# A change to a kernel

A Trainium2 kernel in raw Bass. Each change is traced through the code before it is run; then its result is given, and at the end why.

## The inputs

From the reference program:

~~~python
D_MODEL = 1024
BATCH = 1
SEQ = 512
DEPTH = 1
D_INNER = D_MODEL
M_WIDTH = D_INNER // 2
M_HEADS = 4
M_HEAD_DIM = M_WIDTH // M_HEADS
H_WIDTH = D_INNER - M_WIDTH
H_GROUPS = 8
HYENA_ORDER = 2
N_DIR = 2
CHUNK = 128
FILTER_EMB = 33
FILTER_HIDDEN = 64
N_SIN = 3
DECAY_TARGET = 1e-2
FAST_DECAY_PCT = 0.3
SLOW_DECAY_PCT = 1.5
D_FF = 4 * D_MODEL
N_GATE = 2 * N_DIR * M_HEADS
EPS = 1e-6
OFF_MQ = 0
OFF_MK = OFF_MQ + M_WIDTH
OFF_HV = OFF_MK + M_WIDTH
OFF_HX1 = OFF_HV + H_WIDTH
OFF_HX2 = OFF_HX1 + H_WIDTH
N_CONV = OFF_HX2 + H_WIDTH
OFF_MV = N_CONV
OFF_MO = OFF_MV + M_WIDTH
OFF_GATE = OFF_MO + M_WIDTH
N_IN = OFF_GATE + N_GATE
CHUNK_2 = 64
HEAD_DIM = 64
POOL_WINDOWS = (2, 4, 8, 16)
POOL_WIDTH = D_MODEL // 4
POOL_GROUP = POOL_WIDTH // len(POOL_WINDOWS)
DSA_WIDTH = 3 * D_MODEL // 8
DSA_HEADS = DSA_WIDTH // HEAD_DIM
FOX_WIDTH = 3 * D_MODEL // 8
FOX_HEADS = FOX_WIDTH // HEAD_DIM
MIX_WIDTH = POOL_WIDTH + DSA_WIDTH + FOX_WIDTH
IDX_HEADS = 8
IDX_DIM = 32
def setup_inputs(seed=0):
    out = dict(first_inputs(seed))
    for name, value in second_inputs(seed + 1).items():
        if name != "x":
            out[name + "_2"] = value
    return out
def setup_inputs(seed=0):
    import zlib
    import numpy as np
    out = dict(_drawn_inputs(seed))
    spreads = {}
    factors = {'norm_g_2': 8.0, 'pool_scale_2': 4.036, 'fox_bf_2': 2.813, 'final_g_2': 2.805}
    for name, (base, spread) in spreads.items():
        noise = np.random.default_rng([zlib.crc32(name.encode()), seed]).standard_normal(out[name].shape)
        drawn = base * np.exp(spread * noise) if base else spread * noise
        out[name] = __import__('jax').numpy.asarray(drawn.astype(out[name].dtype))
    for name, factor in factors.items():
        out[name] = (out[name] * factor).astype(out[name].dtype)
    return out
~~~

## The kernel

This version passes the check below. Parts that the changes do not touch are left out, as marked.

~~~python
from contextlib import ExitStack
import numpy as np
import concourse.bass as bass
from concourse import mybir
F32 = mybir.dt.float32
F32R = mybir.dt.float32r
ALU = mybir.AluOpType
ACT = mybir.ActivationFunctionType
AX_X = mybir.AxisListType.X
P = 128
S = 512
NT = S // P
D = 1024
ND = D // P
# ... lines 15 to 23 left out
DFF = 4 * D
NFF = DFF // P
# ... lines 26 to 36 left out
GF = 32
# ... lines 38 to 46 left out
ROW_MLP_PRE = ROW_MIX_PRE + ND
ROW_MLSTM_W = ROW_MLP_PRE + ND
ROW_HYENA_W = ROW_MLSTM_W + MH
ROW_NORM2 = ROW_HYENA_W + MH
ROW_POOL = ROW_NORM2 + ND
N_ROWS = ROW_POOL + PW // P
def weight_groups():
    def ch(n0, cols):
        return [(("cv", n0 + j), "ch", P * j, P) for j in range(cols // P)]
    def tok(name, c0, n):
        return [((name, t), f"tok{t}", c0, n) for t in range(NT)]
    def many(name, cols, c0=0):
        return [((name, j), "ch", c0 + P * j, P) for j in range(cols // P)]
    return {
# ... lines 61 to 65 left out
        "mv": ("w_in", OFF_MV, 512, tok("mv", 0, 512)),
        "mo": ("w_in", OFF_MO, 512, tok("mo", 0, 512)),
        "out0": ("w_out", 0, 512, tok("mx00", 0, 512)),
        "out1": ("w_out", 512, 512, tok("mx01", 0, 512)),
# ... lines 70 to 72 left out
        "fg": ("w_in_2", OFF_FG, AW + AH, tok("fg", 0, AW + AH)),
        "fv": ("w_in_2", OFF_FV, AW, tok("fv", 0, AW)),
        "dq": ("w_in_2", OFF_DQ, AW, many("dq", AW)),
        "dk": ("w_in_2", OFF_DK, AW, many("dk", AW)),
        "dv": ("w_in_2", OFF_DV, AW, tok("dv", 0, AW)),
        "dg": ("w_in_2", OFF_DG, AW, tok("dg", 0, AW)),
        "pool": ("w_in_2", 0, 512, many("pv", PW) + many("pg", PW, PW)),
        "fin0": ("w_out_2", 0, 512, tok("fx0", 0, 512)),
        "fin1": ("w_out_2", 512, 512, tok("fx1", 0, 512)),
    }
GROUPS = weight_groups()
GROUP_ORDER = ["hv", "hx1", "hx2", "mq", "mk", "mv", "mo", "out0", "out1", "index", "fq", "fk", "fg", "fv",
               "dq", "dk", "dv", "pool", "dg", "fin0", "fin1"]
K_ORDER = {"out0": (4, 5, 6, 7, 0, 1, 2, 3), "fin0": (0, 1, 6, 7, 2, 5, 3, 4)}
N_BEFORE = 9
UP = 4 * N_BEFORE
DOWN = UP + NFF
PIECE = {g: 4 * n + (2 * NFF if n >= N_BEFORE else 0) for n, g in enumerate(GROUP_ORDER)}
CHANNELS = {"out0": [("yT", j) for j in range(ND)],
# ... lines 92 to 96 left out
def psum_order():
    def group(g):
        return [name for name, *_ in GROUPS[g][3]]
    def turned(lo, hi):
        return [("cvT", n) for n in range(lo, hi)]
# ... lines 102 to 116 left out
    o += begin(3) + end(2) + [("yT", j) for j in range(MH, ND)] + end(3)
    o += group("out0") + [("yT", j) for j in range(MH)] + group("out1") + norm(1)
    o += [("ff1", f) for f in range(NFF)] + [("ff2", n) for n in range(2 * NT)]
# ... lines 120 to 133 left out
    o += [("mT", 2)] + group("fin1")
# ... lines 135 to 151 left out
def constants():
# ... lines 153 to 161 left out
    lo, hi = np.log(1e-2) / 1.5, np.log(1e-2) / 0.3
    deltas = np.abs(np.linspace(lo, hi, HALF, dtype=f32))
# ... lines 164 to 180 left out
    }
def build_program(nc, a, out):
    BANK = bank_table()
    with ExitStack() as ctx:
        def sb(name, shape, dtype=F32):
            return ctx.enter_context(nc.sbuf_tensor(name, shape, dtype))
        def sem(name):
            return ctx.enter_context(nc.semaphore(name))
        raw = sb("raw_weights", [P, 2, 2048])
        wh, wl = sb("weight_high", [P, 2, 1024], F32R), sb("weight_low", [P, 2, 1024], F32R)
        xh, xl = sb("x_high", [P, ND, S], F32R), sb("x_low", [P, ND, S], F32R)
        x = sb("x", [P, NT, D])
        masks = sb("masks", [P, 4, P])
        ident, cut_after, causal, chunk_bias = (masks[:, n, :] for n in range(4))
        colv = sb("colv", [P, N_ROWS])
        fcol = sb("fcol", [FHID, 6])
        row_bc = sb("row_bc", [P, D])
        rows_c = sb("rows_c", [ND2, S + ND2 + 2])
        chunk_reset = rows_c[:, 0:S]
        ident8 = rows_c[:, S:S + ND2]
        is_f, is_b = rows_c[:, S + ND2:S + ND2 + 1], rows_c[:, S + ND2 + 1:]
        gbias = sb("gbias", [ND2, 2])
        fbias = sb("fbias", [AH, 1])
        ones8 = sb("ones8", [ND2, P])
        one_col = sb("one_col", [P, 1])
        minus_half = sb("minus_half", [P, NT * HG])
        sumsq = sb("sumsq", [P, 6, 2, NT])
        rstd = sb("rstd", [P, 6, NT])
        sumsq_h, rstd_h = sb("sumsq_h", [P, NT * HG]), sb("rstd_h", [P, NT * HG])
        sumsq_m, rstd_m = sb("sumsq_m", [P, MH, NT]), sb("rstd_m", [P, MH, NT])
        gcol = sb("gcol", [P, 4, NT, ND2])
        decay = sb("decay", [P, ND2, NT])
        m_start = sb("m_start", [ND2, NT + 1])
        dec8 = sb("dec8", [ND2, NT])
        dblk = sb("dblk", [ND2, ND2, NT])
        den = sb("den", [P, 2, NT])
        gate_w = sb("gate_w", [P, ND, 16])
        gate_wh, gate_wl = sb("gate_high", [P, ND, GF + ND2], F32R), sb("gate_low", [P, ND, GF + ND2], F32R)
        iw = sb("iw", [P, NT, IH])
        fgate_tok = sb("fgate_tok", [P, NT, AH])
        top8 = sb("top8", [P, 8])
        smax = sb("smax", [P, 3, NT])
# ... lines 223 to 229 stand in the diff
            n = int(np.prod(shape))
            o = int(round(kb * 256))
            assert o + n <= main_kb * 256, (kb, shape)
            v = main[0:parts, o:o + n]
            if len(shape) == 2:
                v = v.rearrange("p (a b) -> p a b", b=shape[1])
            if len(shape) == 3:
                v = v.rearrange("p (a b c) -> p a b c", b=shape[1], c=shape[2])
            return v
        spec = [[at(16 * q + 8 * c, NT, S) for c in range(2)] for q in range(2)]
        dft_out = at(32, 2, NF, S)
        dft_in = at(40, 2, NT, S // 2)
        tap_sum = [at(48, NT, S), at(64, NT, S)]
        tap_dif = [at(56, NT, S), at(72, NT, S)]
        sig = [at(48, NT, S), at(56, NT, S), at(64, NT, S)]
        r_e, r_lf = (at(72 + 2 * n, S, parts=ND2) for n in range(2))
        wave_tmp = [at(76 + 2 * n, S) for n in range(2)]
        conv_buf = [at(80 + 2 * n, S) for n in range(8)]
        conv = {n: conv_buf[n % 8 if n >= 8 else (n + 4) % 8] for n in range(NCT)}
        proj = x[:, 0:2, :].rearrange("p a b -> p (a b)").rearrange("p (n c) -> p n c", n=4)
        kT, qT = at(80, MH, S), at(88, MH, S)
        r_den, r_in, r_w, r_m = (at(96 + 2 * n, S, parts=ND2) for n in range(4))
        wave = [at(96 + 2 * n, S) for n in range(2)]
        wave_minus = [[at(kb + 2 * n, S) for n in range(2)] for kb in (100, 108)]
        filt_w4, window, window_b = at(0, 2 * S * 2, parts=FHID), at(16, NT, S), at(24, S)
        hidden = at(26, S, parts=FHID)
        taps_b = [at(28 + 2 * n, S) for n in range(2)]
        sin_arg, sin_turn = at(48, S, parts=FHID), at(50, S, parts=FHID)
        zT = at(52, S, parts=EMB)
        filt_w = [at(54, FHID, parts=EMB), at(54.25, FHID, parts=FHID), at(54.5, FHID, parts=FHID)]
        colrows, frows = at(55, P, parts=N_ROWS), at(55.5, FHID, parts=6)
        xn_first = at(80, NT, D)
        turned = [at(96 + 2 * n, S) for n in range(4)]
        v1 = at(0, NT, MH * (P + 1)).rearrange("p t (h c) -> p t h c", h=MH)
        ktok = [at(52 + 2 * n, NT, P) for n in range(2)]
        kw = [[[at(kb + 1.5 * d + 0.5 * c, P) for c in range(3)] for d in range(2)] for kb in (104, 48)]
        wts = [[at(kb + 2 * d, NT, P) for d in range(2)] for kb in (8.25, 32)]
        state = [[at(kb + 1.75 * d, 3, P + 1) for d in range(2)] for kb in (12.25, 36)]
        inter = [at(kb, NT, P + 1) for kb in (16, 39.5)]
        nd = [at(kb, NT, P + 1) for kb in (18.25, 41.75)]
        hm = at(24, NT, HALF)
        o_gate = x[:, 0:2, :].rearrange("p a b -> p (a b)").rearrange("p (t c) -> p t c", t=NT)
        x_rows = x[0:ND2, 2:4, :].rearrange("p a b -> p (a b)").rearrange("p (t c) -> p t c", c=S)
        r_a, r_b, r_i, r_f = (x_rows[:, n, :] for n in range(4))
        sq_h, sq_m = at(96, NT, HALF), at(72, NT, HALF)
        act = at(0, NFF, S)
        xn_mlp = at(0, NT, D)
        mixed = at(80, NT, D)
        relu = [at(96 + 2 * n, S) for n in range(4)]
        junk = [at(kb, 4, 512) for kb in (56, 48, 48, 64, 64, 64)]
        iqT, ikT = at(0, 2, S), at(4, S)
        iw_T = at(48, S)[ID:ID + IH, :]
        score, work = at(6, 3, S), at(12, 3, S)
        rdot = [at(18 + 2 * n, S) for n in range(2)]
        qkT = {"fq": at(22, 3, S), "fk": at(28, 3, S), "dq": at(34, 3, S), "dk": at(40, 3, S)}
        vtok = {"f": at(46, NT, AW), "d": at(52, NT, AW)}
        gtok = {"f": at(58, NT, AW), "d": at(22, NT, AW)}
        otok = {"f": at(64, NT, AW), "d": at(46, NT, AW)}
        prob = [at(70 + 5 * n, 10 * P) for n in range(3)]
        probT = [at(85 + 5 * n, 10, P) for n in range(2)]
        nf_bc = [at(95 + 2 * n, S) for n in range(2)]
        f_f, f_a, f_n = (at(99 + 2 * n, S, parts=AH) for n in range(3))
        pvT, pgT = at(12, 2, S), at(16, 2, S)
        win = [at(28 + 2 * n, S) for n in range(3)] + [at(0, S)]
        inv_count = at(2, 2, S)
        pooled = [at(99 + 2 * n, S) for n in range(2)]
        def beside(*kbs):
            return [main_split[:, kb * 256:kb * 256 + 1024] for kb in kbs]
        SIDE = {PIECE["out1"]: beside(32, 36), PIECE["out1"] + 1: beside(40, 44),
# ... lines 299 to 305 stand in the diff
        raw_loaded = [sem(f"raw_loaded{n}") for n in range(2)]
        high_ready, split_ready = sem("high_ready"), sem("split_ready")
        piece_used = sem("piece_used")
        xh_ready, xl_ready = sem("xh_ready"), sem("xl_ready")
        act_high, act_split = sem("act_high"), sem("act_split")
        (ld_cols, ld_masks, ld_fcols, ld_filter, ld_filt_w4, ld_window, ld_dft, ld_rows, ld_gate, ld_fb, ld_mix_post,
         ld_mlp_post, ld_final, ld_pool, ld_count, stored) = (sem("ld_" + n) for n in (
             "cols masks fcols filter filt_w4 window dft rows gate fb mix_post mlp_post final pool count stored").split())
        dve_step, act_step, pool_step = sem("dve_step"), sem("act_step"), sem("pool_step")
        consts_set, v1_ones = sem("consts_set"), sem("v1_ones")
        ld_x = [sem(f"ld_x{t}") for t in range(NT)]
        sumsq_ready = [sem(f"sumsq_ready{s}") for s in range(6)]
        rstd_ready = [sem(f"rstd_ready{s}") for s in range(6)]
        rstd_h_ready, rstd_m_ready = sem("rstd_h_ready"), sem("rstd_m_ready")
        x_ready, xn_ready = sem("x_ready"), sem("xn_ready")
        sin_arg_ready, hidden_ready, taps_ready = (sem(n) for n in "sin_arg_ready hidden_ready taps_ready".split())
        conv_ready, q_ready, k_silu, k_ready = (sem(n) for n in "conv_ready q_ready k_silu k_ready".split())
        wave_used, minus_ready, mirror_ready, spec_ready, skip_ready, long_ready = (
            sem(n) for n in "wave_used minus_ready mirror_ready spec_ready skip_ready long_ready".split())
        gate_w_ready, gate_abs, softplus_ready, exp_args, exps_ready, rows_ready, dblk_ready = (
            sem(n) for n in "gate_w_ready gate_abs softplus_ready exp_args exps_ready rows_ready dblk_ready".split())
        kw_ready, first_state, p_ready, h_ready = (sem(n) for n in "kw_ready first_state p_ready h_ready".split())
        sq_h_ready, gsum_h_ready, yn_h_ready = (sem(n) for n in "sq_h_ready gsum_h_ready yn_h_ready".split())
        gated, sumsq_m_ready, yn_m_ready = sem("gated"), sem("sumsq_m_ready"), sem("yn_m_ready")
        act_ready = sem("act_ready")
        rdot_used = sem("rdot_used")
        sel_ready = sem("sel_ready")
        fgate_abs, fsoft_ready, nf_ready = sem("fgate_abs"), sem("fsoft_ready"), sem("nf_ready")
        smax_ready, prob_ready, og_ready = (sem(n) for n in "smax_ready prob_ready og_ready".split())
        win_ready, pool_w_ready = sem("win_ready"), sem("pool_w_ready")
        out_ready = sem("out_ready")
        def full(eng, name):
            b, k = BANK[name]
            eng.wait_ge(bank_full[b], k + 1)
            return ps[b]
        def free(ins, name):
            return ins.then_inc(bank_free[BANK[name][0]], 1)
        def taken(eng, name):
            b, k = BANK[name]
            eng.wait_ge(bank_free[b], k + 1)
        CONV = {n: (n - 8) % NCT + 1 for n in range(NCT)}
        def counts(n):
            if PIECE["out1"] <= n < DOWN or n >= PIECE["fin1"]:
                return False
            return n < DOWN + NFF - 4 if DOWN <= n < DOWN + NFF else n % 4 < 3
        counted = np.cumsum([counts(n) for n in range(4 * len(GROUP_ORDER) + 2 * NFF)]).tolist()
        def used(eng, n):
            if counts(n):
                eng.wait_ge(piece_used, counted[n])
            elif UP <= n < DOWN:
                full(eng, ("ff1", n - UP))
            elif DOWN <= n < DOWN + NFF:
                full(eng, ("ff2", 2 * NT - 1))
            else:
                g = [g for g in GROUP_ORDER if PIECE[g] <= n < PIECE[g] + 4][0]
                full(eng, GROUPS[g][3][-1][0])
        def place_free(eng, n):
            before = [m for m in range(n % 2, n, 2) if m not in SIDE]
            if n not in SIDE and before:
                used(eng, before[-1])
        def piece_shape(n):
            split = SIDE[n] if n in SIDE else [w[:, n % 2, :] for w in (wh, wl)]
            if UP <= n < DOWN + NFF:
                return raw[:, n // 2 % 2, n % 2 * D:(n % 2 + 1) * D], split
            cols = [GROUPS[g][2] for g in GROUP_ORDER if PIECE[g] <= n < PIECE[g] + 4][0]
            return (raw[:, n // 2 % 2, 0:4 * cols].rearrange("p (k c) -> p k c", k=4)[:, n % 2 * 2:n % 2 * 2 + 2, :],
                    [w[:, 0:2 * cols].rearrange("p (k c) -> p k c", k=2) for w in split])
        def low_part(eng, n):
            src, (hi, lo) = piece_shape(n)
            eng.wait_ge(high_ready, n + 1)
            eng.tensor_tensor(lo, src, hi.bitcast(F32), ALU.subtract).then_inc(split_ready, 1)
# ... lines 377 to 399 left out
        def _(sp):
# ... lines 401 to 405 left out
            def weights(g):
# ... lines 407 to 409 left out
                ks = K_ORDER.get(g, range(ND))
                for half in range(2):
                    u = PIECE[g] // 2 + half
# ... lines 413 to 464 left out
            with sp.Fori(0, NFF // 4) as i:
                for j in range(2):
                    sp.wait_ge(split_ready, 4 * i + (UP + 2 * j - 2))
                    for c in range(2):
                        sp.dma_start(raw[:, j, c * D:(c + 1) * D].rearrange("p (k n) -> p k n", k=ND),
                                     w_up[:, :, bass.ds(i * 512 + (2 * j + c) * P, P)]).then_inc(raw_loaded[j], 16)
            w_down = a["w_mlp_out"].rearrange("(f p) n -> f p n", p=P)
            for f in range(0, NFF, 2):
                u = (DOWN + f) // 2
# ... lines 474 to 496 left out
        def _(pe):
# ... lines 498 to 508 left out
            def product(o, left, right, start, stop):
                (lh, ll), (rh, rl) = left, right
                pe.matmul(o, lh, rh, start=start, stop=False)
                pe.matmul(o, lh, rl, start=False, stop=False)
                return pe.matmul(o, ll, rh, start=False, stop=stop)
            def project(g, pieces=range(4)):
                ks = K_ORDER.get(g, range(ND))
                for i in pieces:
                    n = PIECE[g] + i
                    pe.wait_ge(split_ready, n + 1)
                    w = piece_shape(n)[1]
                    for name, kind, c0, cols in GROUPS[g][3]:
# ... lines 521 to 523 left out
                        for kk in range(2):
                            k = ks[2 * i + kk]
                            part = [v[:, kk, c0:c0 + cols] for v in w]
                            if kind == "ch":
                                o, left, right = bank[0:cols, :], part, (xh[:, k, :], xl[:, k, :])
                            else:
                                tok = slice(int(kind[3:]) * P, (int(kind[3:]) + 1) * P)
                                o, left, right = bank[:, 0:cols], (xh[:, k, tok], xl[:, k, tok]), part
                            mm = product(o, left, right, i + kk == 0, i == 3 and kk == 1)
# ... lines 533 to 536 left out
            def project_by_tile(g, between):
# ... lines 538 to 540 left out
                for t, name in enumerate(names):
                    tok = slice(t * P, (t + 1) * P)
                    for i in range(4):
                        n = PIECE[g] + i
                        pe.wait_ge(split_ready, n + 1)
                        w = piece_shape(n)[1]
                        for kk in range(2):
                            k = 2 * i + kk
                            mm = product(ps[BANK[name][0]][:, :], (xh[:, k, tok], xl[:, k, tok]), [v[:, kk, :] for v in w],
                                         k == 0, k == ND - 1)
# ... lines 551 to 562 left out
            def project_index(i, cols, tokens):
                g = "index"
                n = PIECE[g] + i
                pe.wait_ge(split_ready, n + 1)
                w = piece_shape(n)[1]
                for name, kind, c0, width in GROUPS[g][3]:
# ... lines 569 to 571 left out
                    for kk in range(2):
                        k = 2 * i + kk
                        part = [v[:, kk, c0:c0 + width] for v in w]
                        mm = product(bank[0:width, cols], part, (xh[:, k, cols], xl[:, k, cols]), k == 0, k == ND - 1)
# ... lines 576 to 618 left out
            for k in range(ND):
                mm = product(o[0:GF + ND2, :], (gate_wh[:, k, :], gate_wl[:, k, :]), (xh[:, k, :], xl[:, k, :]),
                             k == 0, k == ND - 1)
# ... lines 622 to 646 left out
            def turn_conv(lo):
                for n in range(lo, lo + 4):
# ... lines 649 to 765 left out
            head_begin(3)
            head_end(2)
            for j in range(MH, ND):
                turn_out(j)
            head_end(3)
            project_part("out0", 0)
            turn_out(0)
            turn_out(1)
            project_part("out0", 1)
            turn_out(2)
            project_part("out0", 2)
            turn_out(3)
            project_part("out0", 3)
            project_by_tile("out1", lambda t: turn_earlier(1, t))
            first = [BANK[("ff1", f)] for f in range(8)]
            def up_part(j, cols):
                b = first[j % 8][0]
                w = [v.rearrange("p (k n) -> p k n", k=ND) for v in piece_shape(UP + j)[1]]
                for k in range(ND):
                    mm = product(ps[b][:, cols], [v[:, k, :] for v in w], (xh[:, k, cols], xl[:, k, cols]), k == 0, k == ND - 1)
                return mm
            def project_up(j, cols, tokens):
                b, k = first[j]
                pe.wait_ge(split_ready, UP + j + 1)
                pe.wait_ge(bank_free[b], k)
                mm = up_part(j, cols)
                if tokens[0]:
                    mm.then_inc(bank_full[b], 1)
            project_renewed(1, project_up)
            at_tile[0] += NFF
            for j in range(4, 8):
                b, k = first[j]
                pe.wait_ge(split_ready, UP + j + 1)
                pe.wait_ge(bank_free[b], k)
                up_part(j, slice(0, S)).then_inc(bank_full[b], 1)
            with pe.Fori(1, NFF // 8) as i:
                for j in range(8):
                    b, k = first[j]
                    pe.wait_ge(split_ready, 8 * i + (UP + j + 1))
                    pe.wait_ge(bank_free[b], k + i)
                    up_part(8 + j, slice(0, S)).then_inc(bank_full[b], 1)
            down = [tile(("ff2", n)) for n in range(2 * NT)]
            def down_part(f, n):
# ... lines 809 to 815 stand in the diff
                pe.wait_ge(act_split, f + 1)
                if f < NFF - 4:
                    for n in range(2 * NT):
                        mm = down_part(f, n)
                    mm.then_inc(piece_used, 1)
            for n in range(2 * NT):
                for f in range(NFF - 4, NFF):
                    mm = down_part(f, n)
                made(mm, ("ff2", n))
                if n % 2 == 0:
                    turn_earlier(2, n // 2)
            project_renewed(2, project_index)
            project("fq")
            for n in (("iq", 0), ("iq", 1), ("ik", 0)):
                taken(pe, n)
            o = tile(("iw", 0))
            own = slice(ID, ID + IH)
            for t in range(NT):
                mm = pe.transpose(o[:, t * IH:(t + 1) * IH], iw_T[:, t * P:(t + 1) * P], ident[own, own])
            made(mm, ("iw", 0))
            for i, g in enumerate(("fk", "fg", None), 1):
                for h in range(IH):
                    o = tile(("ix", i, h))
                    r = ID * (h % 4)
                    made(pe.matmul(o[:, 0:(i + 1) * P], iqT[r:r + ID, h // 4, i * P:(i + 1) * P],
                                   ikT[r:r + ID, 0:(i + 1) * P], start=True, stop=True), ("ix", i, h))
                if g:
                    project(g)
            o = tile(("ff", 0))
            for t in range(NT):
                taken(pe, ("fg", t))
                mm = pe.transpose(o[0:AH, t * P:(t + 1) * P], fgate_tok[:, t, :], ident)
            made(mm, ("ff", 0))
            project("fv")
            def scores(kind, h):
                if kind == "f":
                    pe.wait_ge(nf_ready, 1)
                    made(pe.matmul(tile(("nF", h))[:, :], ident8[0:AH, h:h + 1].broadcast_to([AH, P]), f_n, start=True, stop=True), ("nF", h))
                if h % 2 == 0:
                    taken(pe, (kind + "q", h // 2))
                    taken(pe, (kind + "k", h // 2))
                r = HD * (h % 2)
# ... lines 858 to 916 left out
            project_by_tile("fin1", lambda t: None)
            assert at_tile[0] == len(order)
        @block.scalar
        def _(ac):
            done = stepper(ac, act_step)
            done_squares = []
            def square(s, half, t, source):
# ... lines 924 to 926 left out
                ac.activation(junk[s][:, m % 4, :], source, ACT.Square, scale=D ** -0.5, accum_out=sumsq[:, s, half, t:t + 1])\
# ... lines 928 to 934 left out
            def normed(s, t):
                _, n, xn = NORMS[s]
                ac.wait_ge(rstd_ready[n], t + 1)
                ac.activation(xn[:, t, :], x[:, t, :], ACT.Copy, scale=rstd[:, n, t:t + 1]).then_inc(xn_ready, 1)
            def take_norm(s, t):
                for half in range(2):
# ... lines 941 to 943 left out
                    ac.activation(xh[:, 4 * half:4 * half + 4, t * P:(t + 1) * P], v, ACT.Copy).then_inc(xh_ready, 1)
            def high(n):
                src, (hi, _) = piece_shape(n)
                ac.wait_ge(raw_loaded[n // 2 % 2], 32 * (n // 4 + 1))
                place_free(ac, n)
                ac.activation(hi, src, ACT.Copy).then_inc(high_ready, 1)
            def highs(g, *pieces):
                for i in pieces:
                    high(PIECE[g] + i)
            def renew(s, product, after):
                def square_first(t):
                    if s == 2:
                        square(2 * s - 1, 0, t, full(ac, product(t, 0))[:, :])
                square_first(0)
                for t in range(NT):
                    square(2 * s - 1, 1, t, full(ac, product(t, 1))[:, :])
# ... lines 960 to 967 left out
                high(after)
                take_norm(s, NT - 2)
                high(after + 1)
# ... lines 971 to 974 left out
            def conv_bias(n):
# ... lines 976 to 986 left out
                free(ac.activation(proj[:, n % 4, :], o, ACT.Copy), name)
            def take_turned(n):
# ... lines 989 to 991 left out
                free(ac.activation(sig[q][:, :, j * P:(j + 1) * P],
                                   full(ac, name)[:, :].rearrange("p (t c) -> p t c", t=NT), ACT.Copy), name)
# ... lines 994 to 1011 left out
            def take_even(o, name):
                free(ac.activation(o, full(ac, name)[:, :], ACT.Copy), name)
# ... lines 1014 to 1060 left out
            def take_keys(h):
# ... lines 1062 to 1066 left out
                free(ac.activation(ktok[h % 2], full(ac, name)[:, :].rearrange("p (c d) -> p c d", c=NT), ACT.Copy), name)
            def head_begin(h):
                taken(ac, ("gcol",))
                for d in range(2):
# ... lines 1071 to 1081 left out
                    ac.activation(state[h % 2][d][:, 0, :], o[:, 0:P + 1], ACT.Copy).then_inc(first_state, 1)
# ... lines 1083 to 1087 left out
            def head_end(h):
                for d in range(2):
# ... lines 1090 to 1094 left out
                    for c in range(1, NT):
                        n = c if d == 0 else NT - 1 - c
                        i = ac.activation(inter[h % 2][:, n, :], o[:, (c - 1) * (P + 1):c * (P + 1)], ACT.Copy,
                                          scale=gcol[:, 2, n, d * MH + h:d * MH + h + 1])
                    free(i, name)
            def take_out(j):
                name = ("yT", j)
                row = ROW_MLSTM_W + j if j < MH else ROW_HYENA_W + j - MH
                ac.activation(xh[:, j, :], full(ac, name)[:, :], ACT.Copy, scale=scol(row)).then_inc(xh_ready, 1)
# ... lines 1104 to 1107 left out
            for t in range(NT):
                name = ("mv", t)
                free(ac.activation(v1[:, t, :, 0:P], full(ac, name)[:, :].rearrange("p (h c) -> p h c", h=MH), ACT.Copy), name)
            head_begin(0)
            take_spectrum(1)
            take_keys(1)
            highs("mo", 2, 3)
            highs("out0", 0, 1)
            ac.wait_ge(xn_ready, NT)
            for t in range(NT):
                name = ("mo", t)
                free(ac.activation(o_gate[:, t, :], full(ac, name)[:, :], ACT.Sigmoid), name)
            head_begin(1)
            take_keys(2)
            head_end(0)
            head_begin(2)
            take_keys(3)
            head_end(1)
            square_head(0)
            head_begin(3)
            head_end(2)
            square_head(1)
            for j in range(MH, ND):
                take_out(j)
            head_end(3)
            square_head(2)
            square_head(3)
            take_out(0)
            take_out(1)
            highs("out0", 2)
            highs("out0", 3)
            take_out(2)
            take_out(3)
            highs("out1", 0, 1)
            for t in range(NT):
                square(1, 0, t, full(ac, ("mx00", t))[:, :])
            highs("out1", 2, 3)
            high(UP)
            high(UP + 1)
            renew(1, lambda t, half: ("mx01", t), UP + 2)
            first = [BANK[("ff1", f)] for f in range(8)]
            def relu_up(i, j):
                b, k = first[j]
                ac.wait_ge(bank_full[b], i + (k + 1))
                ac.wait_ge(act_ready, 8 * i + (j + 1))
                ac.activation(relu[j % 4], ps[b][:, :], ACT.Relu).then_inc(bank_free[b], 1)
            for j in range(8):
# ... lines 1155 to 1161 stand in the diff
                    ac.wait_ge(raw_loaded[(j + 2) // 2 % 2], 64 * i + 32 * ((UP + j + 2) // 4 + 1))
# ... lines 1163 to 1178 stand in the diff
                    high(DOWN + f + 2)
            ac.wait_ge(act_split, 24)
            highs("index", 0, 1, 2, 3)
            renew(2, lambda t, half: ("ff2", 2 * t + half), PIECE["fq"])
            for j in range(2):
                name = ("iq", j)
                free(ac.activation(iqT[:, j, :], full(ac, name)[:, :], ACT.Copy), name)
            name = ("ik", 0)
            o = full(ac, name)
            for r in range(4):
                ac.activation(ikT[r * ID:(r + 1) * ID, :], o[0:ID, :], ACT.Copy)
            free(ac.activation(iw_T, o[ID:ID + IH, :], ACT.Copy, scale=IH ** -0.5), name)
            def relus(i):
                for h in range(IH):
                    n = (i - 1) * IH + h
                    name = ("ix", i, h)
                    o = full(ac, name)
                    if n >= 2:
                        ac.wait_ge(rdot_used, n - 1)
                    free(ac.activation(rdot[n % 2][:, 0:(i + 1) * P], o[:, 0:(i + 1) * P], ACT.Relu), name)
            def take(g):
                for name, kind, _, _ in GROUPS[g][3]:
                    o = full(ac, name)
                    what, j = name
                    if what in ("fq", "dq"):
                        i = ac.activation(qkT[what][:, j, :], o[:, :], ACT.Copy, scale=HD ** -0.5)
                    elif what in ("fk", "dk"):
                        i = ac.activation(qkT[what][:, j, :], o[:, :], ACT.Copy)
                    elif what in ("fv", "dv"):
                        i = ac.activation(vtok[what[0]][:, j, :], o[:, 0:AW], ACT.Copy)
                    elif what in ("fg", "dg"):
                        i = ac.activation(gtok[what[0]][:, j, :], o[:, 0:AW], ACT.Silu)
                        if what == "fg":
                            i = ac.activation(fgate_tok[:, j, :], o[:, AW:AW + AH], ACT.Copy)
                    elif what == "pv":
                        ac.wait_ge(sel_ready, NT - 1)
                        i = ac.activation(pvT[:, j, :], o[:, :], ACT.Copy)
                    elif what == "pg":
                        i = ac.activation(pgT[:, j, :], o[:, :], ACT.Silu)
                    else:
                        continue
                    free(i, name)
# ... lines 1221 to 1238 left out
            def forget_rows(n, h):
# ... lines 1240 to 1242 left out
                free(ac.activation(nf_bc[n % 2], full(ac, name)[:, :], ACT.Copy), name)
# ... lines 1244 to 1252 left out
            def take_probs(n, kind, h):
                at0 = 0
                for i in range(NT):
# ... lines 1256 to 1260 left out
                    free(ac.activation(probT[n % 2][:, at0:at0 + i + 1, :],
                                       o[:, 0:(i + 1) * P].rearrange("p (s c) -> p s c", s=i + 1), ACT.Copy), name)
# ... lines 1263 to 1274 left out
            for j in range(PW // P):
                taken(ac, ("mix_pool", j))
                ac.activation(xh[:, j, :], pooled[j], ACT.Copy).then_inc(xh_ready, 1)
            def take_heads(j):
                ac.activation(xh[:, 2 + j, :], full(ac, ("mT", j))[:, :], ACT.Copy).then_inc(xh_ready, 1)
# ... lines 1280 to 1286 left out
            highs("fin1", 0, 1, 2, 3)
# ... lines 1288 to 1292 left out
        def _(ve):
# ... lines 1294 to 1304 left out
            def split_norm(s, t):
                for half in range(2):
# ... lines 1307 to 1310 left out
                    ve.tensor_tensor(xl[at_x], v, xh[at_x].bitcast(F32), ALU.subtract).then_inc(xl_ready, 1)
            def lows(g, *pieces):
                for i in pieces:
                    low_part(ve, PIECE[g] + i)
            def split_out(j):
# ... lines 1316 to 1319 left out
                free(ve.scalar_tensor_tensor(out=xl[:, j, :], in0=o[:, :], scalar=scol(row), in1=xh[:, j, :].bitcast(F32),
                                             op0=ALU.mult, op1=ALU.subtract), name)
            def sine_arg(n):
# ... lines 1323 to 1327 left out
                done(ve.tensor_scalar(sin_turn, sin_turn, MAGIC, None, ALU.subtract))
# ... lines 1329 to 1355 left out
            def short_conv(lo):
                for n in range(lo, lo + 4):
# ... lines 1358 to 1376 left out
            def add_odd(even, odd, plus, minus, sign):
# ... lines 1378 to 1380 left out
                done(ve.tensor_tensor(minus, a, b, ALU.subtract))
# ... lines 1382 to 1386 left out
            def products(q, f):
                n = NF * q + f
                up, sp = wave
                for c, (plus, minus) in enumerate(zip(wave, wave_minus[f])):
# ... lines 1391 to 1394 left out
                    ve.tensor_tensor(minus, a, b, ALU.subtract).then_inc(minus_ready, 1)
# ... lines 1396 to 1408 left out
                done(ve.tensor_tensor(k0, k0, wave_tmp[0], ALU.subtract))
            def combine(q, f):
# ... lines 1411 to 1413 left out
                for a, b in ((k1, k1m), (k0, k0m)):
                    done(ve.tensor_tensor(b, a, b, ALU.subtract))
                for a, b in ((k1, k1m), (k0, k0m)):
                    i = ve.scalar_tensor_tensor(out=a, in0=a, scalar=2.0, in1=b, op0=ALU.mult, op1=ALU.subtract)
# ... lines 1418 to 1445 left out
            done(ve.tensor_tensor(r_lf, r_lf, r_a, ALU.subtract))
            done(ve.tensor_tensor_scan(r_b, chunk_reset, r_lf, 0.0, ALU.mult, ALU.add))
            done(ve.tensor_tensor(r_e, r_e, r_b, ALU.subtract))
# ... lines 1449 to 1459 left out
            ve.tensor_tensor(chunks(r_in), m_start[:, 0:NT].rearrange("k (c o) -> k c o", o=1).broadcast_to([ND2, NT, P]),
                             chunks(r_m), ALU.subtract)
            ve.tensor_tensor(chunks(r_w), chunks(r_e), m_last.broadcast_to([ND2, NT, P]), ALU.subtract)
            ve.tensor_tensor(dec8[:, :].rearrange("k (c o) -> k c o", o=1),
                             m_start[:, 0:NT].rearrange("k (c o) -> k c o", o=1), m_last, ALU.subtract).then_inc(exp_args, 1)
# ... lines 1465 to 1583 left out
            for j in range(MH, ND):
# ... lines 1585 to 1595 left out
            def weigh(s, t, half, name, count):
                cols = slice(half * 512, (half + 1) * 512)
                ve.wait_ge(sumsq_ready[2 * s - 1], count)
                free(ve.tensor_tensor(mixed[:, t, cols], full(ve, name)[:, :], row_bc[:, cols], ALU.mult), name)
            def add(s, t):
                for _, name, _ in products_of(s, t):
                    taken(ve, name)
                ve.wait_ge(rstd_ready[2 * s - 1], t + 1)
                ve.wait_ge(ld_x[t], 32)
                for half in range(2):
                    cols = slice(half * 512, (half + 1) * 512)
                    ve.scalar_tensor_tensor(out=x[:, t, cols], in0=mixed[:, t, cols], scalar=rstd[:, 2 * s - 1, t:t + 1],
                                            in1=x[:, t, cols], op0=ALU.mult, op1=ALU.add).then_inc(x_ready, 1)
            def renew(s, after):
                def weigh_first(t):
                    if s == 2:
                        weigh(s, t, *products_of(s, t)[0])
                weigh_first(0)
                for t in range(NT):
                    weigh(s, t, *products_of(s, t)[1])
                    add(s, t)
                    if t >= 2:
                        split_norm(s, t - 2)
                    if t + 1 < NT:
                        weigh_first(t + 1)
                    if t >= 1:
                        take_norm(s, t - 1)
                low_part(ve, after)
                split_norm(s, NT - 2)
                take_norm(s, NT - 1)
                low_part(ve, after + 1)
                split_norm(s, NT - 1)
            def products_of(s, t):
                if s == 1:
                    return [(half, (f"mx0{half}", t), NT * half + t + 1) for half in range(2)]
                return [(half, ("ff2", 2 * t + half), 2 * t + half + 1) for half in range(2)]
            ve.wait_ge(ld_mix_post, 16)
            for t in range(NT):
                weigh(1, t, *products_of(1, t)[0])
            lows("out1", 2, 3)
            low_part(ve, UP)
            low_part(ve, UP + 1)
# ... lines 1638 to 1656 stand in the diff
            ve.wait_ge(ld_mlp_post, 16)
            renew(2, PIECE["fq"])
            name = ("iw", 0)
            free(ve.tensor_copy(iw[:, :, :].rearrange("p t h -> p (t h)"), full(ve, name)[:, 0:NT * IH]), name)
            taken(ve, name)
            n = 0
            for i in range(1, NT):
                w = (i + 1) * P
                sc = score[:, i - 1, 0:w]
                for h in range(IH):
                    n += 1
                    taken(ve, ("ix", i, h))
                    r = rdot[(n - 1) % 2][:, 0:w]
                    if h == 0:
                        ins = ve.tensor_scalar(sc, r, iw[:, i, h:h + 1], None, ALU.mult)
                    else:
                        ins = ve.scalar_tensor_tensor(out=sc, in0=r, scalar=iw[:, i, h:h + 1], in1=sc, op0=ALU.mult, op1=ALU.add)
                    ins.then_inc(rdot_used, 1)
                    ve.wait_ge(rdot_used, n)
                done(ve.memset(score[0:HD, i - 1, w - HD:w], LOWEST))
            def choose(lo, hi):
                rounds = TOPK // 8
                for m in range(lo, hi):
                    i, n = 1 + m // rounds, m % rounds
                    w = (i + 1) * P
                    sc, wk = score[:, i - 1, 0:w], work[:, i - 1, 0:w]
                    src = sc if n == 0 else wk
                    done(ve.max(top8[:, :], src))
                    done(ve.match_replace(wk, top8[:, :], src, TAKEN))
                    if n == rounds - 1:
                        done(ve.tensor_tensor(sc, wk, sc, ALU.is_equal))
                        ve.tensor_scalar(sc, sc, NEG, None, ALU.mult).then_inc(sel_ready, 1)
            name = ("ff", 0)
            free(ve.tensor_scalar(f_f, full(ve, name)[0:AH, :], fbias[:, :], None, ALU.add), name)
            taken(ve, name)
            ve.scalar_tensor_tensor(out=f_a, in0=f_f, scalar=-1.0, in1=f_f, op0=ALU.mult, op1=ALU.max).then_inc(fgate_abs, 1)
            done(ve.tensor_scalar(f_f, f_f, 0.0, None, ALU.min))
            ve.wait_ge(fsoft_ready, 1)
            done(ve.tensor_tensor(f_f, f_a, f_f, ALU.subtract))
            ve.tensor_tensor_scan(f_n, one_col[0:AH, :].broadcast_to([AH, S]), f_f, 0.0, ALU.mult, ALU.add).then_inc(nf_ready, 1)
            def maxima(n, kind, h):
                at0 = 0
# ... lines 1699 to 1739 left out
            for j in range(PW // P):
                ve.wait_ge(xh_ready, XH["mix_pool", j])
                ve.tensor_tensor(xl[:, j, :], pooled[j], xh[:, j, :].bitcast(F32), ALU.subtract).then_inc(xl_ready, 1)
            def split_heads(j):
# ... lines 1744 to 1746 left out
                free(ve.tensor_tensor(xl[:, 2 + j, :], o[:, :], xh[:, 2 + j, :].bitcast(F32), ALU.subtract), name)
# ... lines 1748 to 1750 left out
            ve.wait_ge(split_ready, PIECE["fin0"] + 2)
# ... lines 1752 to 1755 left out
            lows("fin1", 0, 1, 2, 3)
# ... lines 1757 to 1767 left out
        def _(po):
# ... lines 1769 to 1790 left out
            for kind in range(2):
                src = gate_w[:, :, :].rearrange("p k (d j c) -> p k d j c", d=2, j=2)[:, :, :, kind, :]
                hi, lo = (w[:, :, GF * kind:GF * kind + ND2].rearrange("p k (d c) -> p k d c", d=2) for w in (gate_wh, gate_wl))
                done(po.tensor_copy(hi, src))
                po.tensor_tensor(lo, src, hi.bitcast(F32), ALU.subtract).then_inc(gate_w_ready, 1)
            n = 0
            for q in range(2):
                for t in range(NT):
# ... lines 1799 to 1801 left out
                    po.tensor_tensor(tap_dif[q][:, t, :], b, f, ALU.subtract)
                    po.tensor_tensor(f, f, b, ALU.add).then_inc(taps_ready, 1)
                    n += 1
            def mirror(q, f):
# ... lines 1806 to 1818 left out
                po.tensor_tensor(k0, k0, wave_tmp[1], ALU.subtract).then_inc(mirror_ready, 1)
# ... lines 1820 to 1874 left out
            with po.Fori(0, NFF // 8) as i:
# ... lines 1876 to 1882 left out
            def lows(g, *pieces):
                for i in pieces:
                    low_part(po, PIECE[g] + i)
            po.wait_ge(split_ready, PIECE["fq"] + 2)
# ... lines 1887 to 1901 left out
            for j in range(2):
# ... lines 1903 to 1911 left out
                po.tensor_tensor(w, w, v, ALU.subtract).then_inc(win_ready, 1)
# ... lines 1913 to 1931 left out
~~~

## The check

Each version is built for the chip and then run in the instruction-level simulator with its race detector on. The run must end, and the outputs must be finite and agree with the reference within bounds. A version can fail by a data race, a semaphore race, a deadlock, NaN or inf, wrong values, a read of memory that it has not written, or a refusal by the build. The simulator fills memory that was never written with NaN and refuses most reads of bytes that still belong to an earlier tile.

## Change 1, to the kernel above

~~~diff
--- before.py
+++ after.py
@@ -223,7 +223,7 @@
         ssum = sb("ssum", [P, 3, NT])
         pool_w = sb("pool_w", [P, 2, P])
         main_kb = 112
-        with nc.sbuf_tensor("main_split", [P, int(main_kb * 256)], F32R) as main_split:
+        with nc.sbuf_tensor("main_split", [P, 108 * 256], F32R) as main_split:
             pass
         main = sb("main", [P, int(main_kb * 256)])
         def at(kb, *shape, parts=P):
@@ -299,7 +299,11 @@
                 UP: beside(64, 68), UP + 1: beside(72, 76),
                 DOWN + NFF - 4: beside(0, 4), DOWN + NFF - 3: beside(8, 12),
                 **{PIECE["index"] + i: beside(16 + 8 * i, 20 + 8 * i) for i in range(4)},
-                PIECE["fin1"]: beside(95, 104), PIECE["fin1"] + 1: beside(108, 58)}
+                PIECE["fin1"]: beside(95, 104), PIECE["fin1"] + 1: beside(58, 64)}
+        AHEAD = 4
+        act_ahead = [[main_split[:, kb * 256:kb * 256 + S] for kb in (80 + 4 * f, 82 + 4 * f)] for f in range(AHEAD)]
+        def act_parts(f):
+            return act_ahead[f] if f < AHEAD else [v[:, (f - AHEAD) % ND, :] for v in (xh, xl)]
         ps = [ctx.enter_context(nc.psum_tensor(f"bank{n}", [P, 512], F32)) for n in range(8)]
         bank_full = [sem(f"bank_full{n}") for n in range(8)]
         bank_free = [sem(f"bank_free{n}") for n in range(8)]
@@ -809,7 +813,7 @@
                 t, half = n // 2, n % 2
                 w = piece_shape(DOWN + f)[1]
                 tok = slice(t * P, (t + 1) * P)
-                return product(down[n][:, :], (xh[:, f % 8, tok], xl[:, f % 8, tok]), [v[:, half * 512:(half + 1) * 512] for v in w],
+                return product(down[n][:, :], [v[:, tok] for v in act_parts(f)], [v[:, half * 512:(half + 1) * 512] for v in w],
                                f == 0, f == NFF - 1)
             for f in range(NFF):
                 pe.wait_ge(split_ready, DOWN + f + 1)
@@ -1155,7 +1159,7 @@
                 relu_up(0, j)
                 if j >= 2:
                     high(UP + j + 2)
-            with ac.Fori(1, NFF // 8) as i:
+            with ac.Fori(1, NFF // 8 - 1) as i:
                 for j in range(8):
                     relu_up(i, j)
                     src, (hi, _) = piece_shape(UP + j + 2 + 8)
@@ -1163,16 +1167,19 @@
                     ac.activation(hi, src, ACT.Copy).then_inc(high_ready, 1)
             def act_part(f):
                 ac.wait_ge(act_ready, 4 + f + 1)
-                if f < 8:
+                if AHEAD <= f < AHEAD + ND:
                     full(ac, ("ff1", NFF - 1))
-                else:
-                    used(ac, DOWN + f - 8)
-                ac.activation(xh[:, f % 8, :], act[:, f, :], ACT.Copy).then_inc(act_high, 1)
-            for f in range(4):
-                act_part(f)
+                elif f >= AHEAD:
+                    used(ac, DOWN + f - ND)
+                ac.activation(act_parts(f)[0], act[:, f, :], ACT.Copy).then_inc(act_high, 1)
+            for j in range(8):
+                relu_up(NFF // 8 - 1, j)
+                high(DOWN - 8 + j + 2)
+                if j >= 8 - AHEAD:
+                    act_part(j - 8 + AHEAD)
             for f in range(NFF):
-                if f + 4 < NFF:
-                    act_part(f + 4)
+                if f + AHEAD < NFF:
+                    act_part(f + AHEAD)
                 if f + 2 < NFF:
                     if f + 2 == NFF - 4:
                         ac.wait_ge(act_split, 8)
@@ -1638,19 +1645,22 @@
             renew(1, UP + 2)
             for j in range(2, 8):
                 low_part(ve, UP + j + 2)
-            with ve.Fori(1, NFF // 8) as i:
+            with ve.Fori(1, NFF // 8 - 1) as i:
                 for j in range(8):
                     src, (hi, lo) = piece_shape(UP + j + 2 + 8)
                     ve.wait_ge(high_ready, 8 * i + (UP + j + 3))
                     ve.tensor_tensor(lo, src, hi.bitcast(F32), ALU.subtract).then_inc(split_ready, 1)
             def act_part(f):
+                hi, lo = act_parts(f)
                 ve.wait_ge(act_high, f + 1)
-                ve.tensor_tensor(xl[:, f % 8, :], act[:, f, :], xh[:, f % 8, :].bitcast(F32), ALU.subtract).then_inc(act_split, 1)
-            for f in range(4):
-                act_part(f)
+                ve.tensor_tensor(lo, act[:, f, :], hi.bitcast(F32), ALU.subtract).then_inc(act_split, 1)
+            for j in range(8):
+                low_part(ve, DOWN - 8 + j + 2)
+                if j >= 8 - AHEAD:
+                    act_part(j - 8 + AHEAD)
             for f in range(NFF):
-                if f + 4 < NFF:
-                    act_part(f + 4)
+                if f + AHEAD < NFF:
+                    act_part(f + AHEAD)
                 if f + 2 < NFF:
                     low_part(ve, DOWN + f + 2)
             lows("index", 0, 1, 2, 3)
~~~

### Trace

1. Hunks in order.
   - `main_split` shrinks from 112 KiB to 108 KiB per partition; `main` stays at 112.
   - SIDE for `fin1`+1 moves from (108, 58) to (58, 64). New `act_ahead` gives high/low places for f=0..3 at 80..96 KiB, and `act_parts(f)` selects between these and xh/xl.
   - PE `down_part` reads its left operand through `act_parts`.
   - The ACT up loop loses its last trip, which is written out with `act_part(0..3)` at j=4..7. Slot waits are renumbered.
   - DVE gets the mirrored edit.

2. Extent of the F32R view. The largest kb left is 104 in `beside(95, 104)`, which ends at 108. `act_ahead` ends at 80+4·3+2+2 = 96. Both fit in 108·256 elements. `main` keeps its size, so the total is unchanged, and the view still starts where `main` starts.

3. Does the unrolled trip keep its piece numbers? UP=36 and DOWN=68. Old trip i=3 handled UP+24+j+2 = 62+j. The new `high(DOWN - 8 + j + 2)` is also 62+j. The raw wait inside `high` is 32·(n//4+1). For j=0 that is 32·16=512; the loop form gives 64·3+32·(38//4+1) = 192+320 = 512. For j=7, n=69: 32·18=576, and 192+32·(45//4+1) = 576. Equal. DVE waits `high_ready` n+1 = 63+j, and the old 8·3+36+j+3 is 63+j. These counts agree.

4. Could `place_free` in `high` block? For n=62 the previous same-parity piece is 60, so `full` is asked for ("ff1",24), already awaited by `relu_up(3,0)`. For n=69 it is piece 67, ff1 31, awaited by `relu_up(3,7)`. No new blocking wait.

5. Could `act_part(0)` at j=4 deadlock? It waits for `act_ready` 5. `relu_up` itself waits for 8i+j+1 = 29 at that point, so 5 is already met; f=3 needs 8. DVE waits `act_high` f+1 after `low_part(66)`, and ACT issues `high(66)` then `act_part(0)` in that order. PE reaches DOWN after its ff1 work and waits `act_split`. No cycle.

6. Slot reuse in xh/xl. f=4..11 use slots 0..7 and wait for ff1 31, the last up matmul reading xh. f=12 uses slot 0, previously f=4, and waits `used(DOWN+4)`. f=31 uses slot 3, previously f=23, and waits `used(DOWN+23)`, which `counts` includes because 23<28. DVE writes xl only after `act_high` f+1, behind the same wait. Closed.

7. Who else holds 80..96 while f=0..3 live? `mixed = at(80, NT, D)` covers exactly that range. In renew 1, DVE reads `mixed` in `add` and signals `x_ready`. The new norm, its projection and the ff1 banks follow from that, and ACT writes 80 only after ff1 28, so the read is ordered first. In renew 2, DVE writes `mixed[:, 0, 0:512]` only after ("ff2",0) is full. PE has then issued every f<28 product, f=0..3 included, and the Trainium skill's TensorE page says matmuls complete in program order. `relu` is at 96..104, so it is disjoint. Closed.

8. Operands of the new places: ACT and DVE write F32R in SBUF, as with xh and xl, and PE reads two [P,128] left slices. The product shape is unchanged: 128 tokens by 512 columns.

9. SIDE of `fin1`+1: high at 58..62, low at 64..68. Occupants are `gtok["f"]` 58..64, `otok["f"]` 64..70 and `junk[3..5]` at 64. Is `otok["f"]` still needed? `K_ORDER["fin0"]` and `o += [("mT", 2)] + group("fin1")` put mT 2 last. The head-taking and transpose lines are partly left out, so this point is not decided from them.

10. Is `junk[5]` live with that piece? `junk = [at(kb, 4, 512) for kb in (56, 48, 48, 64, 64, 64)]`: 4·512·4 bytes = 8 KiB, so index 5 is 64..72, with slots at 64, 66, 68 and 70. `square` writes `junk[s][:, m % 4, :]`. The renewals square their products with s = 2·s−1, which is 1 and 3; 5 is the index for the final projection; `sumsq` has six entries. The old places 108..112 and 58..62 missed 64..72 altogether.

11. Run `project_by_tile("fin1", ...)`. For t=0 PE reads all four pieces and completes fx1 tile 0. For t=1, 2 and 3 it reads piece `fin1`+1 again, with its low part at 64..68. ACT squares for fx0 can start once those banks are full, and the fx1 tile 0 square once that tile is full. Four squares rotate through all four slots, so 64..66 and 66..68 are both overwritten.

12. Does any wait hold ACT back? The printed ACT order is `highs("fin1", 0, 1, 2, 3)`, with the closing lines left out. If the fx0 squares follow it, they meet PE's reads of the low part. If they precede it, the four fx1 squares still follow, tile 0's while PE reads the low part for tiles 1..3. Bank-full waits order a square only after its own tile. The three earlier squares cover three slots, so at least one falls in 64..68 before tile 3's last read is signalled.

13. Would numbers suffer too? An overwritten low part would hold squares instead of small residues, so fx1 could also be wrong. The unordered ACT write against the PE read is met first by the race detector. The `act_ahead` part traces clean. The forecast is a data race at 64..68 KiB during the last projection; the remaining doubt is the left-out final squares.

Verdict before the run: it fails with a data race (chance of passing: 12 in 100).

### Result

The version failed with a data race.

~~~text
RaceCondition: Single-core race (core 0)
WRITE(main) without proper synchronization with prior op READ(main_split) which is PE instruction #4374, but this WRITE is only synchronized with PE instructions through #4342.
Prior Instruction I-5230 :  PE Matmult out=[dt.float32@bank0_set:[[512, 128], [1, 512]]] in=[dt.float32r@main_split_set+16384:[[27648, 128], [1, 512]], dt.float32r@x_high_set+1152:[[4096, 128], [1, 128]]] start_tensor_calc=False stop_tensor_calc=False tile_size=(128, 128) tile_position=(0, 0) 
Current Instruction I-6846 : ACT Activation wait:S[sumsq_ready4]>=6 out=[dt.float32@main_set+16384:[[28672, 128], [1, 512]], dt.float32@sumsq_set+40:[[48, 128], [1, 1]]] in=[dt.float32@x_set:[[4096, 128], [1, 512]], 0, 0.03125, 0] func=ActivationFunctionType.Square  update:S[sumsq_ready5]++1
~~~

## Trying a fix

Steps 10 to 12 found it: ACT I-6846 writes `main`+16384, 64 KiB, in `junk[5]`; PE #4374 reads `main_split`+16384, the low part of `fin1`+1, and ACT is synchronized only through #4342. The low part needs 4 KiB off `junk[5]`, inside 108 KiB: `pooled`'s dead 99..103.

~~~diff
--- before.py
+++ after.py
@@ -300,5 +300,5 @@
                 DOWN + NFF - 4: beside(0, 4), DOWN + NFF - 3: beside(8, 12),
                 **{PIECE["index"] + i: beside(16 + 8 * i, 20 + 8 * i) for i in range(4)},
-                PIECE["fin1"]: beside(95, 104), PIECE["fin1"] + 1: beside(58, 64)}
+                PIECE["fin1"]: beside(95, 104), PIECE["fin1"] + 1: beside(58, 99)}
         AHEAD = 4
         act_ahead = [[main_split[:, kb * 256:kb * 256 + S] for kb in (80 + 4 * f, 82 + 4 * f)] for f in range(AHEAD)]
~~~

The low part now lies at 99..103, between the other `fin1` places at 95..99 and 104..108 and clear of `junk[5]` at 64..72. DVE waits for ACT's copies of `pooled` before `lows("fin1", ...)`, so the reuse is ordered after them. Sizes and counts stay. The risk is an access to 99..103 in the left-out closing lines, or a later fault that the race hid; both look unlikely. Chance of passing: 88 in 100.

The patched version passed the check.

The run confirms that low weights at KiB 99 to 103 meet no race in the simulator and that the outputs agree; it was not run on a chip. The patch cures the overlap and adds no wait. It keeps the 108 KiB view and the ahead places, and gives up only the place 64 to 68. "`pooled`'s dead 99..103" rested partly on left-out closing lines; no run tested a hunk alone.

## Why change 1 failed

The deciding rule: two places of one hand-laid buffer may overlap only if the later write is ordered after the earlier uses of those bytes. The message shows that this order is missing here. Before the change, `beside(108, 58)` kept the piece at KiB 108 to 112 and 58 to 62, disjoint from `junk[5]`. A chip would be at risk too: the Trainium skill's architecture page calls unsynced concurrent access to one memory a real hazard, and squares could replace low weights. That is not run.

The trace in hindsight. Step 10 decided it, by laying `junk[5]` over the new low part. The details of the writer were guessed from left-out lines. Step 11's "ACT squares for fx0 can start once those banks are full" takes the banks for the source; the s = 5 square reads `x` in SBUF. Step 12's "Bank-full waits order a square only after its own tile" does not fit this square, which reads no bank; some of the lines that hold it back are left out. Its count of three earlier squares over three slots was not needed: the square reported is half 0, t = 0, already in the first slot, and PE's unordered read is in tile 1. Step 9 also names `gtok["f"]`, which is cleared for the simulator, since the patched version keeps the high part at 58 to 62. It no longer places anything over `otok["f"]` for this piece; the failing run had already written and read the low part there, and reported only the square. The ahead places at 80 to 96 pass unchanged in the patched version.

To carry over. When a weight piece moves within a hand-laid buffer, compare its new range with every other use of those bytes that is not ordered before the piece's write or after its last read. Include the discarded elementwise output of an activation used only for its sum.
